# A change to a kernel

A Trainium2 kernel in raw Bass. Each change is traced through the code before it is run; then its result is given, and at the end why.

## The inputs

From the reference program:

~~~python
D_MODEL = 1024
BATCH = 1
SEQ = 512
DEPTH = 1
MIX_WIDTH = D_MODEL
MOBA_HEADS = 4
MOBA_WIDTH = MIX_WIDTH // 4
MOBA_DH = MOBA_WIDTH // MOBA_HEADS
MOBA_BLOCK = 256
MOBA_TOPK = 3
MOBA_Q_CHUNK = 16
MLSTM_HEADS = 4
MLSTM_WIDTH = MIX_WIDTH // 2
MLSTM_DV = MLSTM_WIDTH // MLSTM_HEADS
MLSTM_DQK = MLSTM_DV // 2
MLSTM_CHUNK = 64
MLSTM_CONV = 4
NSA_HEADS = 4
NSA_WIDTH = MIX_WIDTH - MOBA_WIDTH - MLSTM_WIDTH
NSA_DH = NSA_WIDTH // NSA_HEADS
NSA_CMP_LEN = 32
NSA_CMP_STRIDE = 16
NSA_CMP_HIDDEN = 256
NSA_SEL_BLOCK = 64
NSA_TOPN = 8
NSA_WINDOW = 512
NSA_Q_CHUNK = 64
D_FF = 4 * D_MODEL
NORM_EPS = 1e-6
NEG_INF = -1e30
IN_SPLITS = (
    MOBA_WIDTH, MOBA_WIDTH, MOBA_WIDTH,
    MLSTM_HEADS * MLSTM_DQK, MLSTM_HEADS * MLSTM_DQK,
    MLSTM_WIDTH, MLSTM_WIDTH,
    MLSTM_HEADS, MLSTM_HEADS,
    NSA_WIDTH,
    NSA_DH, NSA_DH, NSA_DH, NSA_DH, NSA_DH, NSA_DH,
    3 * NSA_HEADS,
)
D_IN = sum(IN_SPLITS)
kernel_name = 'hybrid_moba_mlstm_nsa_trunk'
def setup_inputs(seed: int = 0) -> dict:
    key = jax.random.key(seed)
    ks = jax.random.split(key, 14)
    f32 = jnp.float32
    def normal(k, shape, scale):
        return jax.random.normal(k, shape, f32) * scale
    qk_width = 2 * MLSTM_HEADS * MLSTM_DQK
    i_bias = normal(ks[5], (DEPTH, MLSTM_HEADS), 0.1)
    f_bias = jnp.linspace(3.0, 6.0, MLSTM_HEADS, dtype=f32)[None, :] + normal(ks[6], (DEPTH, MLSTM_HEADS), 0.1)
    return {
        'x': normal(ks[0], (BATCH, SEQ, D_MODEL), 1.0),
        'norm_g': 1.0 + normal(ks[1], (DEPTH, 4, D_MODEL), 0.02),
        'w_in': normal(ks[2], (DEPTH, D_MODEL, D_IN), D_MODEL ** -0.5),
        'mlstm_conv_w': normal(ks[3], (DEPTH, MLSTM_CONV, qk_width), MLSTM_CONV ** -0.5),
        'mlstm_conv_b': normal(ks[4], (DEPTH, qk_width), 0.02),
        'mlstm_gate_b': jnp.stack([i_bias, f_bias], axis=1),
        'nsa_cmp_pe': normal(ks[7], (DEPTH, 2, NSA_CMP_LEN, NSA_DH), 0.02),
        'nsa_cmp_w1': normal(ks[8], (DEPTH, 2, NSA_CMP_LEN * NSA_DH, NSA_CMP_HIDDEN), (NSA_CMP_LEN * NSA_DH) ** -0.5),
        'nsa_cmp_w2': normal(ks[9], (DEPTH, 2, NSA_CMP_HIDDEN, NSA_DH), NSA_CMP_HIDDEN ** -0.5),
        'head_g': 1.0 + normal(ks[10], (DEPTH, MIX_WIDTH), 0.02),
        'w_out': normal(ks[11], (DEPTH, MIX_WIDTH, D_MODEL), MIX_WIDTH ** -0.5),
        'w_mlp1': normal(ks[12], (DEPTH, D_MODEL, D_FF), D_MODEL ** -0.5),
        'w_mlp2': normal(ks[13], (DEPTH, D_FF, D_MODEL), D_FF ** -0.5),
    }
def setup_inputs(seed=0):
    import zlib
    import numpy as np
    out = dict(_drawn_inputs(seed))
    spreads = {}
    factors = {'mlstm_conv_b': 7.032, 'nsa_cmp_pe': 5.116, 'head_g': 3.844}
    for name, (base, spread) in spreads.items():
        noise = np.random.default_rng([zlib.crc32(name.encode()), seed]).standard_normal(out[name].shape)
        drawn = base * np.exp(spread * noise) if base else spread * noise
        out[name] = jnp.asarray(drawn.astype(out[name].dtype))
    for name, factor in factors.items():
        out[name] = (out[name] * factor).astype(out[name].dtype)
    return out
~~~

## The kernel

This version passes the check below. Parts that the changes do not touch are left out, as marked.

~~~python
from contextlib import ExitStack
import concourse.bass as bass
from concourse import mybir
ALU = mybir.AluOpType
ACT = mybir.ActivationFunctionType
AX = mybir.AxisListType
F32 = mybir.dt.float32
F32R = mybir.dt.float32r
BF16 = mybir.dt.bfloat16
I32 = mybir.dt.int32
P = 128
SEQ = 512
D = 1024
NT = SEQ // P
NC = D // P
DH = 64
DV = 128
HEADS = 4
FF = 4 * D
# ... lines 20 to 22 left out
NCMP = (SEQ - CMP_LEN) // CMP_STRIDE + 1
NP_ = NCMP + 1
MQ, MK, MV, LQ, LK, LV, LO, LI, LF, NQ, KC, VC, KSL, VSL, KWN, VWN, NG, DIN = (
    0, 256, 512, 768, 1024, 1280, 1792, 2304, 2308, 2312, 2568, 2632, 2696, 2760, 2824, 2888, 2952, 2964)
# ... lines 27 to 44 stand in the diff
NU = NT * len(PAIRS)
ML_UNITS = [(p, i) for p in range(2) for i in range(NT)]
ML_BANK = [2, 0]
S_BANK = [2, 3, 0, 1, 7]
# ... lines 49 to 61 left out
PRODUCTS = [(0, 2, True), (3, 4, True), (4, 2, False), (6, 4, False), (5, 2, False), (2, 4, True), (1, 2, False)]
# ... lines 63 to 77 left out
SLOT = {s: n for n, s in enumerate(SLOTS)}
SLOT0 = C_MLP - (C_WO - C_CMP)
def by_sums(n):
    return SLOTS[n][0] == "down" and SLOTS[n][1] < LAST and SLOTS[n][2] in SUM_SLOTS
POOL_SLOTS = [n for n in range(1, len(SLOTS)) if not by_sums(n)]
SUMS = [n for n in range(len(SLOTS)) if by_sums(n)]
def ring_slot(c):
# ... lines 85 to 91 stand in the diff
def split_no(c):
    return c if c < C_CMP else c - (C_WO - C_CMP)
def build(nc, x, norm_g, w_in, conv_w, conv_b, gate_b, cmp_pe, cmp_w1, cmp_w2, head_g, w_out, w1, w2, out):
    ctx = ExitStack()
    with ctx:
        base = (nc.sbuf_base + 63) // 64 * 64
        cursor = [base]
        def at(name, shape, dt, offset):
            return nc.alloc_sbuf_tensor_at(name, shape, dt, offset=offset)
        def put(name, shape, dt):
            size = 2 if dt == BF16 else 4
            for d in shape[1:]:
                size *= d
            size = (size + 63) // 64 * 64
            cursor[0] += size
            return at(name, shape, dt, cursor[0] - size)
        raw = [put(f"raw{r}", [P, CHUNK], F32) for r in range(RAW)]
        ring_h = [put(f"ring_h{r}", [P, CHUNK], F32R) for r in range(3)]
        ring_l = [put(f"ring_l{r}", [P, CHUNK], F32R) for r in range(3)]
        o_xt = cursor[0]
        xT_h = put("xT_h", [P, NC, SEQ], F32R)
        xT_l = put("xT_l", [P, NC, SEQ], F32R)
# ... lines 114 to 117 left out
        xres = put("xres", [P, NT, D], F32)
        gain_a = put("gain_a", [P, D], F32)
        ident = put("ident", [P, P], F32)
        zero1 = put("zero1", [P, 1], F32)
        eps1 = put("eps1", [P, 1], F32)
        stat = put("stat", [P, 256], F32)
# ... lines 124 to 150 left out
        lv1 = at("lv1", [P, NT, HEADS, DV + 1], F32, o_a)
# ... lines 152 to 155 left out
        o_m = o_a + 32896
        mqT = at("mqT", [P, 2, SEQ], F32, o_m)
        mkT = at("mkT", [P, 2, SEQ], F32, o_m + 4096)
        nqT = at("nqT", [P, 2, SEQ], F32, o_m + 8192)
        gain_b = at("gain_b", [P, D], F32, o_m + 8192)
        mq_lo, mk_lo = at("mq_lo", [P, 2, SEQ], F32R, o_m), at("mk_lo", [P, 2, SEQ], F32R, o_m + 4096)
        nk_lo = at("nk_lo", [P, 2, SEQ], F32R, o_m + 12288)
        kselT = at("kselT", [P, SEQ], F32, o_m + 12288)
        kwinT = at("kwinT", [P, SEQ], F32, o_m + 14336)
        zB = at("zB", [P, NT, BN], F32, o_m + 16384)
        hid = at("hid", [P, NT, HEADS, DV + 1], F32, o_m + 22848)
        mq_st = at("mq_st", [P, HEADS, SEQ], F32R, o_m + 22848)
        o_p = o_m + 31104
        probs = at("probs", [P, 3, SEQ], F32, o_p)
# ... lines 170 to 175 stand in the diff
        ysq = at("ysq", [P, SEQ], F32, o_p + 10240)
        junk = at("junk", [P, D], F32, o_p + 8192)
        o_r = o_p + 12288
        g_row = at("g_row", [HEADS, 3, SEQ], F32, o_r)
        m_split = at("m_split", [HEADS, 2, SEQ], F32R, o_r)
        nq_lo = at("nq_lo", [P, 2, SEQ], F32R, o_r)
        mk_st = [at("mk_st0", [P, 2, SEQ], F32R, o_m + 8192), at("mk_st1", [P, 2, SEQ], F32R, o_r)]
        mk_odd = [at("mk_odd0", [P, SEQ], F32R, o_cg), at("mk_odd1", [P, SEQ], F32R, o_r + 4096)]
        junk_w = at("junk_w", [P, D], F32, o_m)
# ... lines 185 to 200 left out
        ps = ctx.enter_context(nc.psum_tensor("ps", [P, 8, 512], F32))
        SS_X, SS_ML, SS_NSA, SS_MB, SS_O, SS_X1, SS_Y = 0, 4, 20, 36, 52, 56, 60
        R_X, R_ML, R_NSA, R_MB, R_O, R_X1, R_Y = 68, 72, 88, 104, 120, 124, 128
        NMAX, RSUM, WK, ROOT = 132, 180, 228, 244
        BASE = 4
        def half_rows(m):
            return slice(DH * m, DH * m + DH)
# ... lines 208 to 211 left out
        def block_of(grid_, odd, i, j):
            if odd:
                return grid_[:, i, j, :]
            up = slice(i.start + 1, i.stop + 1) if isinstance(i, slice) else i + 1
            return grid_[:, j, up, :]
        def sem(name):
# ... lines 218 to 224 stand in the diff
        mq_hi, mq_lo_ready, mk_hi, mk_lo_ready = (sem(n) for n in ("mq_hi", "mq_lo_ready", "mk_hi", "mk_lo_ready"))
        nq_in, mk_in, mq_in = sem("nq_in"), [sem("mk_in0"), sem("mk_in1")], [sem("mq_in0"), sem("mq_in1")]
        ml_in = [sem("ml_in0"), sem("ml_in1")]
        dup_in = sem("dup_in")
        stored = sem("stored")
        consts = sem("consts")
        hi_done, lo_done = sem("hi_done"), sem("lo_done")
        part_used, cmp_used = sem("part_used"), sem("cmp_used")
        x_sq, hn_ready, xt_done, xh_ready, xl_ready = (sem(n) for n in
                                                      ("x_sq", "hn_ready", "xt_done", "xh_ready", "xl_ready"))
        lo_first = sem("lo_first")
# ... lines 236 to 238 left out
        job_done = sem("job_done")
        read_v, read_a = sem("read_v"), sem("read_a")
# ... lines 241 to 265 left out
        sum_ready, sum_lo = sem("sum_ready"), sem("sum_lo")
        down_done, acc_ready, y_sq, res_ready = sem("down_done"), sem("acc_ready"), sem("y_sq"), sem("res_ready")
        base_ready = sem("base_ready")
        yg_ready = sem("yg_ready")
# ... lines 270 to 276 stand in the diff
                return job_done, {C_B + 1: J_B + 4, C_LQ: J_CONV + 2, C_LK: J_CONV + 4, C_LO + 1: J_LO + 4,
                                  C_KVS: J_KS + 1, C_NQ: J_NQ + 2, C_LV + 1: J_LV + 4, C_MQ: J_MQ + 2,
                                  C_MK: J_MK + 2}[c]
            return wo_done, {C_WO + 2: 7, C_WO + 3: 8}[c]
        def slot_free(n):
            if n < 8:
                return released(C_WO + n // 2)
# ... lines 284 to 337 left out
        def size(c):
            n = chunk_parts(c)[0]
            return n * (4 if n > 256 else 8)
        def grid(t, c):
            n = chunk_parts(c)[0]
            return t[:, 0:size(c)].rearrange("p (k n) -> p k n", n=n)
        block = ctx.enter_context(nc.Block())
        @block.sync
        def _(sp):
            def load_chunk(c):
                if c == C_CMP + 2:
                    sp.wait_ge(silu_done, 4)
                elif c == C_CMP + 3:
                    pass
                elif C_WO <= c < C_WO + RAW:
                    sp.wait_ge(cmp_used, c - C_WO + 1)
                elif c >= RAW:
# ... lines 355 to 360 stand in the diff
                for j, ((n0, n), src) in enumerate(parts):
                    if C_CMP <= c < C_WO:
                        dst = view[DH * j:DH * j + DH, :, :]
                    elif C_WO <= c:
                        kk = src.shape[1]
                        dst = view[:, k0:k0 + kk, :]
                        k0 += kk
                    else:
                        dst = view[:, :, n0:n0 + n]
                    sp.dma_start(dst, src).then_inc(raw_in[raw_slot(c)], 16)
# ... lines 371 to 377 stand in the diff
            load_x(2)
            load_x(3)
            sp.dma_start(rows[0:16, :], conv_w[0].rearrange("k (c p) -> (k c) p", p=P)).then_inc(small_in, 16)
            sp.dma_start(rows[16:20, :], conv_b[0].rearrange("(c p) -> c p", p=P)).then_inc(small_in, 16)
            sp.dma_start(rows[20:28, :], head_g[0].rearrange("(c p) -> c p", p=P)).then_inc(small_in, 16)
            sp.dma_start(pe_rows[:].rearrange("l (j d) -> l j d", j=2), cmp_pe[0].rearrange("j l d -> l j d")).then_inc(small_in, 16)
            with nc.allow_non_contiguous_dma(reason="eight gate biases"):
                sp.dma_start(gb[:], gate_b[0].rearrange("j h -> h j")).then_inc(small_in, 16)
            load_chunk(2)
            for s in range(2):
                sp.dma_start(w2k[:, :, s, :], cmp_w2[0, 0].rearrange("(t p) d -> p t d", p=P)).then_inc(small_in, 16)
            sp.dma_start(w2v[:], cmp_w2[0, 1].rearrange("(t p) d -> p t d", p=P)).then_inc(small_in, 16)
            for c in CHUNK_ORDER[3:]:
                if c == C_WO:
                    sp.wait_ge(hn_ready, NT)
                    sp.dma_start(gain_a[:], norm_g[0, 1:2, :].to_broadcast([P, D])).then_inc(gain1_in, 16)
                if c == C_WO + 2:
                    for h in range(HEADS):
                        p, m = divmod(h, 2)
                        sp.wait_ge(nq_lo_ready, h + 1)
                        sp.dma_start(nq_st[half_rows(1 - m), h, :].bitcast(F32), nq_lo[half_rows(m), p, :].bitcast(F32)).then_inc(nq_in, 16)
                load_chunk(c)
            def load_up(q):
                if q < 2:
                    sp.wait_ge(lo_done, split_no(C_MLP - 2 + q) + 1)
                else:
                    for j in range(2):
                        sp.wait_ge(*slot_low(SLOT["up", 2 * (q - 2) + j]))
                sp.dma_start(raw[q % 2][:].rearrange("p (k n) -> p k n", k=8),
                             w1[0, :, 2 * P * q:2 * P * (q + 1)].rearrange("(k p) n -> p k n", p=P)).then_inc(raw_in[q % 2], 16)
            def load_down(b):
                if b == 0:
                    sp.wait_ge(hmt_done, 2 * NT)
                else:
                    sp.wait_ge(*slot_low(SLOT["down", b - 1, 5]))
                    sp.wait_ge(*slot_low(SLOT["down", b - 1, 4]))
                    sp.wait_ge(sum_ready, 4 * b)
                src = w2[0, 512 * b:512 * b + 512, :].rearrange("(q f p) n -> p q f n", q=2, f=2)
                for j in range(2):
                    dst, part = (raw_d[:, j], src[:, j]) if b == LAST else (raw_d[:, :, j], src[:, :, j])
                    sp.dma_start(dst.rearrange("p a n c -> p a (n c)"), part).then_inc(d_in[j], 16)
            for kind, h in MB_ORDER:
                p, m = divmod(h, 2)
                if kind == "k":
                    sp.wait_ge(mk_hi, h + 1)
                    sp.dma_start(mk_st[p][half_rows(1 - m), m, :].bitcast(F32),
                                 mk_st[p][half_rows(m), m, :].bitcast(F32)).then_inc(mk_in[p], 16)
                    if m == 1:
                        sp.wait_ge(mk_lo_ready, 2 * p + 2)
# ... lines 427 to 429 left out
                else:
                    sp.wait_ge(mq_lo_ready, h + 1)
# ... lines 432 to 434 left out
            sp.wait_ge(s_done, 2 * NU)
            sp.dma_start(gain_b[:], norm_g[0, 2:3, :].to_broadcast([P, D])).then_inc(gain2_in, 16)
# ... lines 437 to 445 left out
            sp.wait_ge(*slot_low(SLOT["down", LAST - 1, 2]))
            sp.dma_start(gain_a[:], norm_g[0, 3:4, :].to_broadcast([P, D])).then_inc(gain3_in, 16)
            for t in range(NT):
                for k, half in enumerate((1, 0)):
                    sp.wait_ge(res_ready, 2 * t + k + 1)
                    h0 = 512 * half
                    sp.dma_start(out[0, t * P:(t + 1) * P, h0:h0 + 512], xres[:, t, h0:h0 + 512]).then_inc(stored, 16)
            sp.wait_ge(stored, 16 * 2 * NT)
        def raw_full(c):
            return 16 * sum(len(chunk_parts(k)[1]) for k in range(c + 1) if raw_slot(k) == raw_slot(c))
        @block.gpsimd
        def _(pool):
            nc.gpsimd.memset(ident[:], 0.0).then_inc(consts, 1)
# ... lines 459 to 480 left out
            def low_half(c):
                pool.wait_ge(hi_done, split_no(c) + 1)
# ... lines 483 to 491 left out
            def nq_low(h):
                r = half_rows(h % 2)
                pool.wait_ge(nq_hi, h + 1)
                nc.gpsimd.tensor_tensor(nq_lo[r, h // 2, :], nqT[r, h // 2, :], nq_st[r, h, :].bitcast(F32),
                                        ALU.subtract).then_inc(nq_lo_ready, 1)
                pool.wait_ge(nq_lo_ready, h + 1)
            for h in range(HEADS):
                if h == 2:
                    pool.wait_ge(job_done, J_MB + HEADS)
# ... lines 501 to 530 left out
            pool.wait_ge(lo_done, split_no(C_WO) + 2)
# ... lines 532 to 551 left out
            nc.gpsimd.tensor_tensor(yn, yn, rn, ALU.mult).then_inc(nsa_y, 1)
            for n in POOL_SLOTS:
                pool.wait_ge(hi_done, SLOT0 + n + 1)
# ... lines 555 to 558 left out
                nc.gpsimd.tensor_tensor(slot(ring_l, n), slot_source(n), slot(ring_h, n).bitcast(F32),
                                        ALU.subtract).then_inc(lo_done, 1)
            pool.wait_ge(gain3_in, 16)
            for t in range(NT):
                pool.wait_ge(acc_ready, PER_STRASSEN * LAST + 2 * t + 1)
                nc.gpsimd.tensor_tensor(yg[:, t, :], y[:, t, 0:512], gain_a[:, 0:512], ALU.mult).then_inc(yg_ready, 1)
        @block.scalar
        def _(act):
            def high_half(c):
                act.wait_ge(raw_in[c % RAW], raw_full(c))
                if c == C_WO + 3:
                    act.wait_ge(ml_o, len(ML_UNITS))
                elif c >= 3:
                    act.wait_ge(*released(ring_previous(c)))
                n, r = size(c), ring_slot(c)
                nc.scalar.activation(ring_h[r][:, 0:n], raw[c % RAW][:, 0:n], ACT.Copy).then_inc(hi_done, 1)
            act.wait_ge(eps_set, 1)
            nc.scalar.activation(stat[:, ROOT + 8:ROOT + 9], eps1[:], ACT.Sqrt)
            def root(ss, r, beside=eps1[:]):
                nc.scalar.activation(stat[:, r:r + 1], stat[:, ss:ss + 1], ACT.Sqrt, scale=1.0 / D,
                                     bias=beside).then_inc(root_done, 1)
            def x_root(t):
                act.wait_ge(x_in[t], 16)
                nc.scalar.activation(junk[:], xres[:, t, :], ACT.Square,
                                     accum_out=stat[:, SS_X + t:SS_X + t + 1]).then_inc(x_sq, 1)
# ... lines 584 to 606 stand in the diff
                    act.wait_ge(params_ready, 1)
                nc.scalar.activation(qkT[:, n, :], ps[:, (J_CONV + n) % 8, :], ACT.Identity,
                                     scale=cols[:, 12 + n:13 + n], bias=cols[:, 16 + n:17 + n]).then_inc(conv_lin, 1)
            def conv_sigmoid(n):
                act.wait_ge(conv_acc, n + 1)
                nc.scalar.activation(sig[:, n % 2, :], qkT[:, n, :], ACT.Sigmoid).then_inc(conv_sig, 1)
            for n in range(4):
                conv_linear(n)
# ... lines 615 to 630 stand in the diff
            nc.scalar.activation(g_row[:, 0, :], g_row[:, 0, :], ACT.Exp, scale=-1.0).then_inc(lf_step, 1)
            act.wait_ge(lf_step, 2)
            nc.scalar.activation(g_row[:, 0, :], g_row[:, 0, :], ACT.Ln, bias=1.0).then_inc(lf_ready, 1)
            act.wait_ge(job_done, J_KV + 1)
            act.wait_ge(params_ready, 2)
            nc.scalar.activation(blk[:, :, NCMP], peT[:], ACT.Copy).then_inc(blk_ready, 1)
            for a in range(2):
                src = ps[:, J_KV % 8, :].rearrange("p (n b) -> p b n", b=16)[:, :, a:a + NCMP]
                last = nc.scalar.activation(blk[:, 16 * a:16 * a + 16, 0:NCMP], src, ACT.Copy)
                last.then_inc(read_a if a else blk_ready, 1)
            act.wait_ge(job_done, J_KS + 1)
            nc.scalar.activation(kselT[0:DH, :], ps[0:DH, J_KS % 8, :], ACT.Copy).then_inc(ks_ready, 1)
            nc.scalar.activation(kwinT[DH:P, :], ps[DH:P, J_KS % 8, :], ACT.Copy).then_inc(read_a, 1)
            act.wait_ge(ks_ready, 1)
# ... lines 645 to 652 stand in the diff
            act.wait_ge(job_done, J_GC + 1)
# ... lines 654 to 660 stand in the diff
                nc.scalar.activation(mqT[:, p, :], ps[:, (J_MQ + p) % 8, :], ACT.Copy, scale=DH ** -0.5).then_inc(read_a, 1)
            act.wait_ge(job_done, J_MK + 2)
            act.wait_ge(dup_in, 32)
            for k, keys_ in enumerate((kselT, kwinT)):
                nc.scalar.activation(nk_st[:, k, :], keys_[:], ACT.Copy).then_inc(nk_hi, 1)
            def nq_high(h):
                r = half_rows(h % 2)
                nc.scalar.activation(nq_st[r, h, :], nqT[r, h // 2, :], ACT.Copy).then_inc(nq_hi, 1)
            act.wait_ge(gcol_ready, 1)
            for h in range(HEADS):
                if h == 2:
                    act.wait_ge(read_a, reads(J_NQ + 1)[1])
                    nq_high(0)
                    nq_high(1)
                act.wait_ge(job_done, J_MB + h + 1)
# ... lines 676 to 680 left out
                act.wait_ge(read_a, reads(J_MB + h)[1])
                nc.scalar.activation(zero1[:], zero1[:], ACT.Copy).then_inc(w_exp, 1)
            nq_high(2)
            nq_high(3)
            def ml_evict(u):
                p, i = ML_UNITS[u]
                act.wait_ge(ml_o, u + 1)
                nc.scalar.activation(hid[:, i, 2 * p:2 * p + 2, :],
                                     ps[:, 7 - u % 2, :].rearrange("p (m d) -> p m d", m=2)[:, :, 0:DV + 1],
                                     ACT.Copy).then_inc(ml_used, 1)
            def ml_squares(u):
                p, i = ML_UNITS[u]
                act.wait_ge(ml_used, u + 1)
                for m in range(2):
# ... lines 695 to 698 left out
                    nc.scalar.activation(junkb[:, 0:DV], hid[:, i, h, 0:DV], ACT.Square,
                                         accum_out=stat[:, c:c + 1]).then_inc(ml_ss, 1)
            def moba_high(n):
# ... lines 702 to 704 left out
                if kind == "k":
                    if h == 0:
                        act.wait_ge(cs_done, 1)
                        act.wait_ge(read_v, reads(J_MK + 1)[1])
                    if h == 2:
                        act.wait_ge(co_done, 2)
                    nc.scalar.activation(mk_st[p][r, m, :], mkT[r, p, :], ACT.Copy).then_inc(mk_hi, 1)
                else:
                    if h == 0:
                        act.wait_ge(ml_y, 2)
                        act.wait_ge(read_a, reads(J_MQ + 1)[1])
                    nc.scalar.activation(mq_st[r, h, :], mqT[r, p, :], ACT.Copy).then_inc(mq_hi, 1)
            for u in range(len(ML_UNITS)):
# ... lines 718 to 722 left out
                if u == 3:
                    act.wait_ge(kv_cmp, 1)
                    nc.scalar.activation(kcT[:], ps[:, 4, 0:NP_], ACT.Copy).then_inc(kc_ready, 1)
# ... lines 726 to 734 left out
            def exp(s):
# ... lines 736 to 739 left out
                nc.scalar.activation(probs[:, s % 3, 0:w], ps[:, S_BANK[s % 5], 0:w], ACT.Exp,
                                     bias=stat[:, NMAX + s:NMAX + s + 1],
                                     accum_out=stat[:, RSUM + s:RSUM + s + 1]).then_inc(p_ready, 1)
            def copy_t(u):
# ... lines 744 to 747 left out
                nc.scalar.activation(block_of(pT[:, g % 2], 1, i, slice(0, i + 1)),
                                     ps[:, 5, 0:(i + 1) * P].rearrange("p (j q) -> p j q", q=P), ACT.Copy).then_inc(pt_a, 1)
            def copy_o(g):
# ... lines 751 to 753 left out
                nc.scalar.activation(oT[:], ps[:, O_BANK[g], :], ACT.Copy).then_inc(ot_ready, 1)
# ... lines 755 to 850 left out
            def a_high(q):
# ... lines 852 to 854 left out
                nc.scalar.activation(a_h[:, q % 2, 0:3], squares_of(q)[:, 1:4, :], ACT.Copy).then_inc(ah_ready, 1)
            def a_sum_high(q):
                nc.scalar.activation(a_h[:, q % 2, 3:7], a_sum[q % 2][:], ACT.Copy).then_inc(sh_ready, 1)
# ... lines 858 to 915 left out
            for f in range(FB):
                nc.scalar.activation(last_h[:, f, :], ps[:, up_bank(FB * LAST + f), :], ACT.Copy).then_inc(ah_ready, 1)
            for j in range(4):
                down_high(LAST, j)
            for t in range(NT):
                for e in range(2):
# ... lines 922 to 925 left out
                    nc.scalar.activation(raw[0][:, 0:512], y[:, t, 512 * e:512 * e + 512], ACT.Square,
                                         accum_out=stat[:, cc:cc + 1]).then_inc(y_sq, 1)
# ... lines 928 to 931 left out
        def _(dve):
# ... lines 933 to 942 left out
            def rsqrt_step(r):
                v, a, yv = wide[:, 0:16], wide[:, 16:32], stat[:, r:r + 16]
                link(nc.vector.tensor_tensor(a, yv, yv, ALU.mult))
                link(nc.vector.tensor_tensor(a, a, v, ALU.mult))
                return nc.vector.scalar_tensor_tensor(yv, a, 1.5, yv, ALU.add, ALU.mult)
# ... lines 948 to 952 left out
            def rsqrt1(ss, r, root, n, offset=-0.5 * EPS):
                v, a, yv = stat[:, WK:WK + 1], stat[:, WK + 8:WK + 9], stat[:, r:r + 1]
                dve.wait_ge(root_done, n)
                link(nc.vector.tensor_scalar(v, stat[:, ss:ss + 1], -0.5 / D, offset, ALU.mult, ALU.add))
                link(nc.vector.reciprocal(yv, stat[:, root:root + 1]))
# ... lines 958 to 993 stand in the diff
            dve.wait_ge(params_t, 1)
            nc.vector.tensor_copy(cols[:], ps[:, PARAM_BANK, 0:28]).then_inc(params_ready, 1)
            nc.vector.tensor_copy(peT[:], ps[:, PARAM_BANK, 64:96]).then_inc(params_ready, 1)
            def silu(n):
                dve.wait_ge(conv_sig, n + 1)
                nc.vector.scalar_tensor_tensor(qkT[:, n, :], qkT[:, n, :], 1.0 if n < 2 else DH ** -0.5,
                                               sig[:, n % 2, :], ALU.mult, ALU.mult).then_inc(silu_done, 1)
            for n in range(4):
                dve.wait_ge(conv_lin, n + 1)
                for back in (1, 2, 3):
# ... lines 1004 to 1008 left out
                    else:
                        ins.then_inc(read_v, 1)
                dve.wait_ge(read_v, reads(J_CONV + n)[1])
                nc.vector.tensor_copy(stat[:, WK:WK + 1], stat[:, WK:WK + 1]).then_inc(conv_acc, 1)
# ... lines 1013 to 1020 left out
            dve.wait_ge(job_done, J_LI + 1)
            nc.vector.scalar_tensor_tensor(g_row[:, 1, :], ps[0:HEADS, J_LI % 8, :], gb[:, 0:1], g_row[:, 0, :],
                                           ALU.add, ALU.subtract).then_inc(read_v, 1)
            dve.wait_ge(read_v, reads(J_LI)[1])
            link(nc.vector.tensor_tensor_scan(g_row[:, 2, :], g_row[:, 1, :], g_row[:, 1, :], 0.0, ALU.max, ALU.max))
            nc.vector.tensor_tensor(g_row[:, 0, :], g_row[:, 0, :], g_row[:, 2, :], ALU.add).then_inc(read_v, 1)
            dve.wait_ge(consts, 2)
            nc.vector.tensor_reduce(fold[:], ident[:].rearrange("p (g n) -> p n g", n=NP_), AX.X, ALU.add
                                    ).then_inc(fold_ready, 1)
            dve.wait_ge(job_done, J_GC + 1)
# ... lines 1031 to 1040 stand in the diff
            for k, keys_ in enumerate((kselT, kwinT)):
                dve.wait_ge(nk_hi, k + 1)
                nc.vector.tensor_tensor(nk_lo[:, k, :], keys_[:], nk_st[:, k, :].bitcast(F32), ALU.subtract).then_inc(nk_lo_ready, 1)
            dve.wait_ge(job_done, J_H + 1)
            for j in range(2):
                last = nc.vector.tensor_copy(hsb[:, j, :], ps[:, CMP_BANK[j], 0:CMP_HID])
            last.then_inc(read_v, 1)
            dve.wait_ge(job_done, J_H + 2)
            nc.vector.tensor_copy(cg[:, 0], ps[:, HT_BANK, 0:4 * NP_].rearrange("p (t n) -> p t n", t=2)).then_inc(read_v, 1)
            def gelu():
                dve.wait_ge(read_v, READER.count("v"))
# ... lines 1052 to 1056 left out
                nc.vector.tensor_tensor(cg[:, 2], cg[:, 2], cg[:, 1], ALU.mult).then_inc(gelu_arg, 1)
# ... lines 1058 to 1091 left out
            def cmp_probs():
# ... lines 1093 to 1098 left out
                nc.vector.tensor_tensor(cv, cv, wide[:, 32:48].rearrange("p (a o) -> p a o", o=1).to_broadcast([P, 16, NP_]),
                                        ALU.mult).then_inc(cs_ready, 1)
# ... lines 1101 to 1115 left out
            for u, (p, i) in enumerate(ML_UNITS):
                w = (i + 1) * P
                for m in range(2):
# ... lines 1119 to 1123 left out
                    nc.vector.tensor_tensor(probsT[:, s % 3, 0:w].rearrange("p (j t) -> p j t", t=P),
                                            ps[:, ML_BANK[u % 2] + m, 0:w].rearrange("p (j t) -> p j t", t=P),
                                            block_of(W[:, h // 2], h % 2, i, slice(0, i + 1)), ALU.mult).then_inc(ml_p, 1)
# ... lines 1127 to 1310 left out
            def a_low(q):
# ... lines 1312 to 1315 left out
                nc.vector.tensor_tensor(a_l[:, q % 2, 3:7], a_sum[q % 2][:], a_h[:, q % 2, 3:7].bitcast(F32),
                                        ALU.subtract).then_inc(al_ready, 1)
# ... lines 1318 to 1334 left out
            def b_sum_low(b, k):
                n = SLOT["down", b, SUM_SLOTS[k]]
                dve.wait_ge(hi_done, SLOT0 + n + 1)
                nc.vector.tensor_tensor(slot(ring_l, n), slot_source(n), slot(ring_h, n).bitcast(F32),
                                        ALU.subtract).then_inc(sum_lo, 1)
# ... lines 1340 to 1358 left out
            for b in range(LAST):
# ... lines 1360 to 1377 left out
                for k in range(7):
# ... lines 1379 to 1391 left out
                    if b == LAST - 1 and 1 <= k <= 4:
                        f = k - 1
                        dve.wait_ge(ah_ready, 2 * LAST + f + 1)
                        nc.vector.tensor_tensor(last_l[:, f, :], ps[:, up_bank(FB * LAST + f), :], last_h[:, f, :].bitcast(F32),
                                                ALU.subtract).then_inc(al_ready, 1)
# ... lines 1397 to 1405 left out
        def _(pe):
            def mm3(o, sh, sl, mh, ml, start, stop):
                nc.tensor.matmul(o, sh, mh, start=start, stop=False)
                nc.tensor.matmul(o, sh, ml, start=False, stop=False)
                return nc.tensor.matmul(o, sl, mh, start=False, stop=stop)
            def bank_free(n):
                if n >= 8:
                    pe.wait_ge(*reads(n - 8))
            def chunk(c):
                pe.wait_ge(lo_done, split_no(c) + 1)
                if c in SHARED:
                    pe.wait_ge(lo_first, SHARED.index(c) + 1)
                r = ring_slot(c)
                return grid(ring_h[r], c), grid(ring_l[r], c)
# ... lines 1420 to 1437 stand in the diff
                        elif t == NT - 1:
                            last.then_inc(part_used, 1)
                        if q == 0 and t < NT - 1:
                            x_transposes(t + 1)
            def token_group(j0, c0, n):
                for q in range(2):
                    wh, wl = chunk(c0 + q)
                    for t in range(NT):
                        if q == 0:
                            bank_free(j0 + t)
                        for k in range(4):
                            kk = 4 * q + k
                            last = mm3(ps[:, (j0 + t) % 8, 0:n], xT_h[:, kk, t * P:(t + 1) * P], xT_l[:, kk, t * P:(t + 1) * P],
                                       wh[:, k, :], wl[:, k, :], kk == 0, kk == NC - 1)
                        if q == 1:
                            last.then_inc(job_done, 1)
                        elif t == NT - 1:
                            last.then_inc(part_used, 1)
            def feature_group(j0, c):
# ... lines 1457 to 1477 stand in the diff
                    last = nc.tensor.transpose(ps[0:HEADS, job % 8, t * P:(t + 1) * P], zB[:, t, b0:b0 + HEADS], ident[:])
                last.then_inc(job_done, 1)
            feature_group(J_KV, C_KVS)
            feature_group(J_NQ, C_NQ)
            bank_free(J_GC)
            pe.wait_ge(read_v, reads(J_LF)[1])
            for k, r in enumerate((1, 0)):
                for t in range(NT):
# ... lines 1486 to 1492 stand in the diff
                bank_free(J_MB + h)
                if h == 0:
                    pe.wait_ge(m_ready, 2)
                nc.tensor.matmul(ps[:, (J_MB + h) % 8, :], sel[:, h, :], m_split[:, 0, :], start=True, stop=False)
                nc.tensor.matmul(ps[:, (J_MB + h) % 8, :], sel[:, h, :], m_split[:, 1, :], start=False, stop=True).then_inc(job_done, 1)
            pe.wait_ge(*reads(J_MQ))
            pe.wait_ge(*reads(J_MQ + 1))
            pe.wait_ge(blk_ready, 2)
            pe.wait_ge(*reads(J_KV))
            for q in range(4):
                c = C_CMP + q
                pe.wait_ge(raw_in[raw_slot(c)], raw_full(c))
# ... lines 1505 to 1512 left out
                last.then_inc(job_done if q == 3 else cmp_used, 1)
# ... lines 1514 to 1523 left out
            def ml_values(u):
                p, i = ML_UNITS[u]
                pe.wait_ge(ml_p, 2 * u + 2)
                if u == 1:
                    pe.wait_ge(*reads(J_MB + HEADS - 1))
# ... lines 1529 to 1560 left out
            pe.wait_ge(*reads(J_MK + 1))
            pe.wait_ge(*reads(J_MB))
            ml_scores(0)
            pe.wait_ge(*reads(J_MB + 1))
            pe.wait_ge(read_v, reads(J_H)[1])
# ... lines 1566 to 1571 left out
            last.then_inc(job_done, 1)
# ... lines 1573 to 1677 left out
            def project(t, half, k_lo, k_hi):
                for k in range(k_lo, k_hi):
                    kset, kk = divmod(k, 4)
                    wh, wl = grid(ring_h[ring_slot(C_WO + 2 * kset + half)], C_WO), grid(ring_l[ring_slot(C_WO + 2 * kset + half)], C_WO)
# ... lines 1682 to 1734 left out
            def up_part(f, t0, t1):
                wh, wl = mlp_slot(SLOT["up", f])
# ... lines 1737 to 1744 left out
            def product(b, k, s, wh, wl):
                a, _, fresh = PRODUCTS[k]
# ... lines 1747 to 1757 left out
            def down(b):
                pe.wait_ge(al_ready, 2 * b + 2)
                for k in range(7):
                    wh, wl = mlp_slot(SLOT["down", b, k])
                    for s in range(2):
                        product(b, k, s, wh, wl)
            def down_last():
                slots = [mlp_slot(SLOT["down", LAST, j]) for j in range(4)]
                pe.wait_ge(al_ready, 2 * LAST + FB)
                for t in range(NT):
                    if t >= 2:
                        pe.wait_ge(acc_ready, PER_STRASSEN * (LAST - 1) + (12 if t == 2 else 14))
                    for e in range(2):
                        for f in range(FB):
                            wh, wl = slots[2 * e + f // 2]
# ... lines 1773 to 1808 left out
~~~

## The check

Each version is built for the chip and then run in the instruction-level simulator with its race detector on. The run must end, and the outputs must be finite and agree with the reference within bounds. A version can fail by a data race, a semaphore race, a deadlock, NaN or inf, wrong values, a read of memory that it has not written, or a refusal by the build. The simulator fills memory that was never written with NaN and refuses most reads of bytes that still belong to an earlier tile. The race detector takes semaphore waits and drains, with what follows from them, as order. Queue order serves between TensorE's matmuls and transposes, except in the row-tile case below; on another engine it does not order a compute instruction's write after an earlier compute instruction's read, whatever the distance. It also counts as data races, when nothing orders them, two engines on one PSUM bank and 32-partition quadrant, reads included; two matmuls from different row tiles of one tiling mode into one bank and quadrant; and two Pool instructions in which different Q7 cores both read or both write the same 16 partitions, the cores being counted from each operand's start partition. A wait on an engine's compute instruction covers its earlier compute instructions. Most reads of SBUF or PSUM bytes last written under another tensor's name are refused, padding included.

## Change 1, to the kernel above

~~~diff
--- before.py
+++ after.py
@@ -27,18 +27,19 @@
 BV, BS, BW, BG, BI, BF, BN = 0, 256, 320, 384, 396, 400, 404
 CHUNK = 2048
 RAW = 2
-C_B, C_LQ, C_LK, C_LO, C_KVS, C_NQ, C_LV, C_MQ, C_MK, C_CMP, C_WO, C_MLP = 0, 2, 3, 4, 6, 7, 8, 10, 11, 12, 16, 20
+C_LV, C_B, C_LQ, C_LK, C_LO, C_KVS, C_NQ, C_MQ, C_MK, C_CMP, C_WO, C_MLP = 0, 2, 4, 5, 6, 8, 9, 10, 11, 12, 16, 20
 FB = 4
 NB = FF // P // FB
-J_B, J_CONV, J_LO, J_LI, J_LF, J_KV, J_KS, J_NQ, J_GC, J_LV, J_MQ, J_MK, J_MB, J_H = (
-    0, 4, 8, 12, 13, 14, 15, 16, 18, 19, 23, 25, 27, 31)
+J_LV, J_B, J_CONV, J_LO, J_LI, J_LF, J_KV, J_KS, J_NQ, J_GC, J_MQ, J_MK, J_MB, J_H = (
+    0, 4, 8, 12, 16, 17, 18, 19, 20, 22, 23, 25, 27, 31)
 NJOB = 33
 HT_BANK = 4
-PARAM_BANK = 7
-READER = "vvvv" "vvvv" "aaaa" "v" "v" "a" "a" "aa" "a" "vvvv" "aa" "vv" "aaaa" "vv"
+PARAM_BANK = 3
+X_BANK = [4, 2, 4, 6]
+READER = "vvvv" "vvvv" "vvvv" "aaaa" "v" "v" "a" "a" "aa" "a" "aa" "vv" "aaaa" "vv"
 K_ORDER = [2, 3, 4, 5, 6, 7, 0, 1]
 PAIRS = [("sel", 0), ("sel", 1), ("win", 0), ("win", 1), ("moba", 0), ("moba", 1)]
-SHARED = (0, 1)
+SHARED = ()
 CHUNK_ORDER = [*range(C_MQ), C_CMP + 2, C_CMP + 3, *range(C_MQ, C_CMP + 2), *range(C_WO, C_MLP)]
 CMP_BANK = [7, 0]
 N_NSA = 4
@@ -85,7 +86,7 @@
     return c % 3 if c < C_CMP else [1, 2, 0, 3][(c - C_WO) % 4]
 def ring_previous(c):
     if C_WO <= c < C_WO + 3:
-        return [C_MQ, C_MK, C_LV + 1][c - C_WO]
+        return [C_MQ, C_MK, C_NQ][c - C_WO]
     return c - 3 if c < C_CMP else c - 4
 def raw_slot(c):
     return {C_CMP + 2: 2, C_CMP + 3: 3}.get(c, c % RAW)
@@ -170,6 +171,8 @@
         probsT = at("probsT", [P, 3, SEQ], F32, o_p + 6144)
         sig = at("sig", [P, 2, SEQ], F32, o_p)
         oT = at("oT", [P, SEQ], F32, o_p + 6144)
+        ones_row = at("ones_row", [1, P], F32, o_p)
+        xf = at("xf", [P, NC, P], F32, o_m + 4096)
         blk = at("blk", [P, CMP_LEN, NP_], F32, o_p + 8192)
         raw += [at("raw2", [P, CHUNK], F32, o_p), at("raw3", [P, CHUNK], F32, o_m + 22848)]
         work = at("work", [P, SEQ], F32, o_p + 8192)
@@ -218,7 +221,9 @@
             return ctx.enter_context(nc.semaphore(name))
         x_in = [sem(f"x_in{t}") for t in range(NT)]
         small_in = sem("small_in")
-        gain0_in = sem("gain0_in")
+        gain0_in, gain0_wide, ones_set = sem("gain0_in"), sem("gain0_wide"), sem("ones_set")
+        first_y, first_t, first_used = sem("first_y"), sem("first_t"), sem("first_used")
+        xf_low, xf_high = sem("xf_low"), sem("xf_high")
         gain1_in, gain2_in, gain3_in = sem("gain1_in"), sem("gain2_in"), sem("gain3_in")
         raw_in = [sem(f"raw_in{r}") for r in range(RAW + 2)]
         nq_hi, nq_lo_ready, nk_hi, nk_lo_ready = (sem(n) for n in ("nq_hi", "nq_lo_ready", "nk_hi", "nk_lo_ready"))
@@ -270,7 +275,7 @@
         def reads(n):
             return (read_v if READER[n] == "v" else read_a), READER[:n + 1].count(READER[n])
         def released(c):
-            inside = [C_B, C_LO, C_LV, C_WO, C_WO + 1]
+            inside = [C_LV, C_B, C_LO, C_WO, C_WO + 1]
             if c in inside:
                 return part_used, inside.index(c) + 1
             if c < C_WO:
@@ -355,6 +360,10 @@
                     sp.wait_ge(lo_done, split_no(c - RAW) + 1)
                     if c - RAW in SHARED and raw_slot(c) < RAW:
                         sp.wait_ge(lo_first, SHARED.index(c - RAW) + 1)
+                    if c == 2:
+                        sp.wait_ge(first_used, 1)
+                    if c == 3:
+                        sp.wait_ge(job_done, J_LV + 1)
                 view = grid(raw[raw_slot(c)], c)
                 parts = chunk_parts(c)[1]
                 k0 = 0
@@ -371,7 +380,6 @@
             def load_x(t):
                 sp.dma_start(xres[:, t, :], x[0, t * P:(t + 1) * P, :]).then_inc(x_in[t], 16)
             load_x(0)
-            sp.dma_start(gain_a[:], norm_g[0, 0:1, :].to_broadcast([P, D])).then_inc(gain0_in, 16)
             load_chunk(0)
             load_x(1)
             load_chunk(1)
@@ -584,23 +592,30 @@
                 act.wait_ge(x_sq, t + 1)
                 root(SS_X + t, ROOT + t)
             def x_high(t):
-                act.wait_ge(xt_done, t + 1)
+                if t:
+                    act.wait_ge(xt_done, t)
+                else:
+                    act.wait_ge(first_t, 2)
                 for b in range(2):
                     nc.scalar.activation(xT_h[:, 4 * b:4 * b + 4, t * P:(t + 1) * P],
-                                         ps[:, 2 * t + b, :].rearrange("p (c q) -> p c q", c=4),
+                                         ps[:, X_BANK[t] + b, :].rearrange("p (c q) -> p c q", c=4),
                                          ACT.Copy).then_inc(xh_ready, 1)
+            act.dma_start(gain_a[0:1, :], norm_g[0, 0:1, :]).then_inc(gain0_in, 16)
             x_root(0)
+            act.wait_ge(first_t, 1)
+            nc.scalar.activation(xf[:, 0:4, :], ps[:, X_BANK[0], :].rearrange("p (c q) -> p c q", c=4), ACT.Copy).then_inc(xf_low, 1)
+            x_root(1)
             high_half(0)
             x_high(0)
-            x_root(1)
             high_half(1)
+            x_high(1)
             x_root(2)
-            x_high(1)
             x_root(3)
             x_high(2)
             high_half(2)
             x_high(3)
-            high_half(3)
+            for c in (3, 4, 5, 6):
+                high_half(c)
             def conv_linear(n):
                 act.wait_ge(job_done, J_CONV + n + 1)
                 if n == 0:
@@ -615,16 +630,15 @@
                 if n >= 1:
                     conv_sigmoid(n - 1)
                 if n == 1:
-                    high_half(4)
+                    high_half(7)
             conv_sigmoid(3)
-            high_half(5)
-            act.wait_ge(read_v, J_B + NT)
+            act.wait_ge(*reads(J_B + NT - 1))
             nc.scalar.activation(gt[:], zB[:, :, BG:BG + 12], ACT.Sigmoid).then_inc(gates_ready, 1)
-            high_half(6)
+            high_half(8)
             for t in range(NT):
                 act.wait_ge(job_done, J_LO + t + 1)
                 nc.scalar.activation(y[:, t, 256:768], ps[:, (J_LO + t) % 8, :], ACT.Sigmoid).then_inc(read_a, 1)
-            high_half(7)
+            high_half(9)
             act.wait_ge(job_done, J_LF + 1)
             nc.scalar.activation(g_row[:, 0, :], ps[0:HEADS, J_LF % 8, :], ACT.Abs, bias=gb[:, 1:2]).then_inc(lf_step, 1)
             act.wait_ge(lf_step, 1)
@@ -645,8 +659,7 @@
             act.dma_start(kselT[DH:P, :], kselT[0:DH, :]).then_inc(dup_in, 16)
             act.wait_ge(read_a, reads(J_KS)[1])
             act.dma_start(kwinT[0:DH, :], kwinT[DH:P, :]).then_inc(dup_in, 16)
-            high_half(8)
-            high_half(9)
+            high_half(10)
             for p in range(2):
                 act.wait_ge(job_done, J_NQ + p + 1)
                 nc.scalar.activation(nqT[:, p, :], ps[:, (J_NQ + p) % 8, :], ACT.Copy, scale=DH ** -0.5).then_inc(read_a, 1)
@@ -654,7 +667,6 @@
             nc.scalar.activation(gcol[:].rearrange("p t h -> p (t h)"), ps[:, J_GC % 8, 0:16], ACT.Copy).then_inc(gcol_ready, 1)
             nc.scalar.activation(emc[:].rearrange("p t h -> p (t h)"), ps[:, J_GC % 8, 16:32], ACT.Exp,
                                  scale=-1.0).then_inc(read_a, 1)
-            high_half(10)
             high_half(11)
             for p in range(2):
                 act.wait_ge(job_done, J_MQ + p + 1)
@@ -958,36 +970,41 @@
                 link(nc.vector.scalar_tensor_tensor(a, yv, v, yv, ALU.mult, ALU.mult))
                 return nc.vector.scalar_tensor_tensor(yv, a, 1.5, yv, ALU.add, ALU.mult)
             nc.vector.memset(eps1[:], EPS).then_inc(eps_set, 1)
+            nc.vector.memset(ones_row[:], 1.0).then_inc(ones_set, 1)
             link(nc.vector.memset(lv1[:, :, :, DV:DV + 1], 1.0))
             def normalise(t):
                 link(rsqrt1(SS_X + t, R_X + t, ROOT + t, t + 1))
                 if t == 0:
-                    dve.wait_ge(gain0_in, 16)
-                nc.vector.scalar_tensor_tensor(y[:, t, :], xres[:, t, :], stat[:, R_X + t:R_X + t + 1], gain_a[:],
-                                               ALU.mult, ALU.mult).then_inc(hn_ready, 1)
-            def chunk_low(c):
-                dve.wait_ge(hi_done, split_no(c) + 1)
-                n = size(c) // 2
-                r = ring_slot(c)
-                nc.vector.tensor_tensor(ring_l[r][:, 0:n], raw[c % RAW][:, 0:n], ring_h[r][:, 0:n].bitcast(F32),
-                                        ALU.subtract).then_inc(lo_first, 1)
+                    dve.wait_ge(gain0_wide, 1)
+                    for b in range(2):
+                        n = slice(512 * b, 512 * b + 512)
+                        nc.vector.scalar_tensor_tensor(y[:, 0, n], xres[:, 0, n], stat[:, R_X:R_X + 1], ps[:, 6 + b, :],
+                                                       ALU.mult, ALU.mult).then_inc(hn_ready if b else first_y, 1)
+                else:
+                    nc.vector.scalar_tensor_tensor(y[:, t, :], xres[:, t, :], stat[:, R_X + t:R_X + t + 1],
+                                                   ps[:, 6:8, :].rearrange("p b n -> p (b n)"),
+                                                   ALU.mult, ALU.mult).then_inc(hn_ready, 1)
             def x_low(t):
                 for b in range(2):
                     dve.wait_ge(xh_ready, 2 * t + b + 1)
                     nc.vector.tensor_tensor(xT_l[:, 4 * b:4 * b + 4, t * P:(t + 1) * P],
-                                            ps[:, 2 * t + b, :].rearrange("p (c q) -> p c q", c=4),
+                                            ps[:, X_BANK[t] + b, :].rearrange("p (c q) -> p c q", c=4),
                                             xT_h[:, 4 * b:4 * b + 4, t * P:(t + 1) * P].bitcast(F32),
                                             ALU.subtract).then_inc(xl_ready, 1)
             normalise(0)
-            chunk_low(0)
+            dve.wait_ge(first_t, 2)
+            nc.vector.tensor_copy(xf[:, 4:8, :], ps[:, X_BANK[0] + 1, :].rearrange("p (c q) -> p c q", c=4)).then_inc(xf_high, 1)
+            normalise(1)
             x_low(0)
-            normalise(1)
-            chunk_low(1)
+            x_low(1)
             normalise(2)
-            x_low(1)
             normalise(3)
             x_low(2)
             x_low(3)
+            for t in range(NT):
+                dve.wait_ge(job_done, J_LV + t + 1)
+                nc.vector.tensor_copy(lv1[:, t, :, 0:DV], ps[:, (J_LV + t) % 8, :].rearrange("p (h d) -> p h d", h=HEADS)
+                                      ).then_inc(read_v, 1)
             for t in range(NT):
                 dve.wait_ge(job_done, J_B + t + 1)
                 nc.vector.tensor_copy(zB[:, t, :], ps[:, (J_B + t) % 8, 0:BN]).then_inc(read_v, 1)
@@ -1031,10 +1048,6 @@
             nc.vector.tensor_copy(m_split[:, 0, :], g_row[:, 2, :]).then_inc(m_ready, 1)
             dve.wait_ge(m_ready, 1)
             nc.vector.tensor_tensor(m_split[:, 1, :], g_row[:, 2, :], m_split[:, 0, :].bitcast(F32), ALU.subtract).then_inc(m_ready, 1)
-            for t in range(NT):
-                dve.wait_ge(job_done, J_LV + t + 1)
-                nc.vector.tensor_copy(lv1[:, t, :, 0:DV], ps[:, (J_LV + t) % 8, :].rearrange("p (h d) -> p h d", h=HEADS)
-                                      ).then_inc(read_v, 1)
             for p in range(2):
                 dve.wait_ge(job_done, J_MK + p + 1)
                 nc.vector.tensor_copy(mkT[:, p, :], ps[:, (J_MK + p) % 8, :]).then_inc(read_v, 1)
@@ -1420,18 +1433,42 @@
             def x_transposes(t):
                 pe.wait_ge(hn_ready, t + 1)
                 for c in range(NC):
-                    last = nc.tensor.transpose(ps[:, 2 * t + c // 4, (c % 4) * P:(c % 4) * P + P], y[:, t, c * P:(c + 1) * P], ident[:])
+                    last = nc.tensor.transpose(ps[:, X_BANK[t] + c // 4, (c % 4) * P:(c % 4) * P + P], y[:, t, c * P:(c + 1) * P], ident[:])
                 last.then_inc(xt_done, 1)
+            def warm(n):
+                for _ in range(n):
+                    nc.tensor.transpose(ps[:, 0, 0:P], ident[:], ident[:])
             def first_group():
                 pe.wait_ge(consts, 2)
-                x_transposes(0)
-                for t in range(NT):
+                warm(8)
+                pe.wait_ge(ones_set, 1)
+                pe.wait_ge(gain0_in, 16)
+                for b in range(2):
+                    last = nc.tensor.matmul(ps[:, 6 + b, :], ones_row[:], gain_a[0:1, 512 * b:512 * b + 512], start=True, stop=True)
+                last.then_inc(gain0_wide, 1)
+                warm(3)
+                for b in range(2):
+                    pe.wait_ge(hn_ready if b else first_y, 1)
+                    for c in range(4):
+                        last = nc.tensor.transpose(ps[:, X_BANK[0] + b, c * P:c * P + P], y[:, 0, (4 * b + c) * P:(4 * b + c + 1) * P], ident[:])
+                    last.then_inc(first_t, 1)
+                for q in range(2):
+                    pe.wait_ge(xf_high if q else xf_low, 1)
+                    pe.wait_ge(raw_in[q], raw_full(C_LV + q))
+                    w = grid(raw[q], C_LV + q)
+                    for k in range(4):
+                        last = nc.tensor.matmul(ps[:, J_LV % 8, :], xf[:, 4 * q + k, :], w[:, k, :], start=(q == 0 and k == 0),
+                                                stop=(q == 1 and k == 3))
+                    last.then_inc(job_done if q else first_used, 1)
+                    if q == 0:
+                        x_transposes(1)
+                for t in range(1, NT):
                     pe.wait_ge(xl_ready, 2 * t + 2)
                     for q in range(2):
-                        wh, wl = chunk(C_B + q)
+                        wh, wl = chunk(C_LV + q)
                         for k in range(4):
                             kk = 4 * q + k
-                            last = mm3(ps[:, (J_B + t) % 8, 0:BN], xT_h[:, kk, t * P:(t + 1) * P], xT_l[:, kk, t * P:(t + 1) * P],
+                            last = mm3(ps[:, (J_LV + t) % 8, :], xT_h[:, kk, t * P:(t + 1) * P], xT_l[:, kk, t * P:(t + 1) * P],
                                        wh[:, k, :], wl[:, k, :], kk == 0, kk == NC - 1)
                         if q == 1:
                             last.then_inc(job_done, 1)
@@ -1457,21 +1494,23 @@
                 wh, wl = chunk(c)
                 for j in range(2):
                     bank_free(j0 + j)
-                    if j0 + j == PARAM_BANK:
+                    if j0 + j == J_CONV + PARAM_BANK:
                         pe.wait_ge(params_ready, 2)
                     for k in range(NC):
                         last = mm3(ps[:, (j0 + j) % 8, :], wh[:, k, j * P:(j + 1) * P], wl[:, k, j * P:(j + 1) * P],
                                    xT_h[:, k, :], xT_l[:, k, :], k == 0, k == NC - 1)
                     last.then_inc(job_done, 1)
             first_group()
+            token_group(J_B, C_B, BN)
             pe.wait_ge(consts, 13)
             pe.wait_ge(small_in, 16 * 8)
+            pe.wait_ge(*reads(J_LV + PARAM_BANK))
             nc.tensor.transpose(ps[:, PARAM_BANK, 0:28], rows[:], ident[0:28, 0:28])
             nc.tensor.transpose(ps[:, PARAM_BANK, 64:96], pe_rows[:], ident[0:32, 0:32]).then_inc(params_t, 1)
             feature_group(J_CONV, C_LQ)
             feature_group(J_CONV + 2, C_LK)
             token_group(J_LO, C_LO, 512)
-            pe.wait_ge(read_v, J_B + NT)
+            pe.wait_ge(*reads(J_B + NT - 1))
             for job, b0 in ((J_LI, BI), (J_LF, BF)):
                 bank_free(job)
                 for t in range(NT):
@@ -1486,7 +1525,6 @@
                     c = 16 * k + HEADS * t
                     last = nc.tensor.transpose(ps[:, J_GC % 8, c:c + HEADS], g_row[:, r, t * P:(t + 1) * P], ident[0:HEADS, 0:HEADS])
             last.then_inc(job_done, 1)
-            token_group(J_LV, C_LV, 512)
             feature_group(J_MQ, C_MQ)
             feature_group(J_MK, C_MK)
             for h in range(HEADS):
~~~

### Trace

1. Hunks, in order.
- Constants: LV becomes chunks 0-1 and jobs 0-3. B is jobs 4-7, CONV 8-11, LO 12-15, LI/LF 16/17, KV 18, KS 19, NQ 20-21, GC 22. MQ and later jobs stay at 23 and up. PARAM_BANK=3, X_BANK=[4,2,4,6], SHARED=().
- `ring_previous`: the C_WO+2 predecessor becomes C_NQ.
- Tensors: `ones_row` at o_p, `xf` at o_m+4096 (4096 bytes).
- Semaphores: gain0_wide, ones_set, first_y, first_t, first_used, xf_low, xf_high.
- `released`: list reordered.
- SP: two waits before chunks 2 and 3; the broadcast gain load is removed.
- ACT: one-row gain load, xf low copy, reordered `high_half` and `x_high`.
- DVE: ones memset, normalise from PSUM banks 6-7, xf high copy, LV reads first, `chunk_low` removed.
- PE: warm transposes, gain outer product, a plain F32 product for token tile 0, LV first, then B.

2. Job numbering. READER has 4+4+4+4+1+1+1+1+2+1+2+2+4+2 = 33 entries, which is NJOB. DVE reads LV (1-4), B (5-8), conv (9-12), then LI. The gate sigmoid waits `*reads(J_B + NT - 1)`, read_v 8, which is right. ACT reads LO, KV, KS, NQ, GC, MQ in READER's order. This closes.

3. Ring. LV is chunks 0-1, B 2-3, LQ 4, LK 5, LO 6-7, KVS 8, NQ 9, MQ 10, MK 11.
- `high_half(3)` waits released(0) = part_used 1, given by PE at t=3, q=0 of the first group.
- `high_half(6)` waits released(3) = job_done 8, and B needs only chunks 2 and 3.
- `high_half(7)` waits job_done J_CONV+2=10, already required by `conv_linear(1)`.
- `high_half(9)` waits part_used 3, given in LO.
- `high_half(11)` waits released(8) = job_done 20, the KS job.
- Slots for C_WO, +1, +2 are 1, 2, 0, and chunks 10, 11, 9 occupy 1, 2, 0. No cycle appears here.

4. Could raw[0] or raw[1] be refilled under the F32 product? PE waits `raw_full(C_LV + q)`, reads raw[q], and increments first_used (q=0) or job_done (q=1). SP waits `first_used, 1` before chunk 2 and job_done 1 before chunk 3, besides lo_done. These waits also keep the next raw_in increments away from PE's wait. Closed. Pool's `low_half` body is left out; nothing printed shows whether it takes all of a chunk once SHARED is empty, though PE's lo_first wait is gone consistently.

5. Gain. ones_row is written by the DVE memset (ones_set) and gain_a[0:1] by ACT's DMA (gain0_in 16). PE waits both, then writes banks 6 and 7; each output is 512 fp32, exactly one bank. DVE waits gain0_wide. Its two-bank read in normalise(1) has one PSUM tensor input, and the Trainium skill's page on advanced details allows one instruction to read several banks. The later gain_a DMA waits hn_ready 4, which follows PE's reads through gain0_wide. `sig` overwrites ones_row only after conv jobs 8 and 9. Closed.

6. Memory moves. xf covers o_m+4096 to 8192, as mkT does; mkT is written after the MK jobs, after xf's reads by job_done. lv1 is now filled earlier, but its ones column was already memset at the start, so its region had to survive from there. Other aliases lie in omitted lines.

7. Transpose banks, over time.
- Tile 0: PE fills bank 4 (first_t 1), then bank 5 (first_t 2).
- Tile 1: banks 2 and 3, after hn_ready 2; x_high(1) waits xt_done 1, which is the first increment because tile 0 no longer gives one.
- Tile 2: banks 4 and 5, issued after `xl_ready, 2 * t + 2` = 4 at t=1. x_low(0) has therefore read both banks, after x_high(0).
- Tile 3: banks 6 and 7, after hn_ready 4, so all gain reads are over.
- LV jobs 2 and 3 write banks 2 and 3, after x_low(1), covered by xl_ready 4.
- B jobs 4-7 write banks 4-7 after xl_ready 8.
PE's writes are ordered against the readers.

8. Are the readers ordered against each other? The check counts reads of one bank and quadrant by two engines. For ordinary x_high/x_low pairs, DVE waits `xh_ready, 2 * t + b + 1` before reading `X_BANK[t] + b`; ACT has finished that bank and may be only on the next. Safe.
Tile 0 has two extra reads. ACT's xf low copy reads bank 4 after first_t 1; DVE's next bank 4 read is x_low(0) b=0, after xh_ready 1, which covers that earlier ACT instruction.
DVE's extra read is:
`dve.wait_ge(first_t, 2)` then `nc.vector.tensor_copy(xf[:, 4:8, :], ps[:, X_BANK[0] + 1, :]...)`, bank 5, all 128 partitions.
ACT's x_high(0) is `act.wait_ge(first_t, 2)` followed by b=0 on bank 4 and b=1 on `X_BANK[t] + b` = bank 5, all 128 partitions.

9. Does anything order those two bank 5 reads? Before x_high(0), ACT waits for eps_set 1, x_in[0], x_sq 1, first_t 1, x_in[1], x_sq 2, raw_in[0] for chunk 0, and first_t 2. The eps_set increment is on DVE's eps1 memset, ahead of the copy, the x_sq increments are ACT's own, x_in and raw_in come from SP's initial loads, and first_t comes from PE. The latest DVE event behind first_t 2 is hn_ready 1, the second half of normalise(0), which precedes the DVE copy. `high_half(0)` has no released wait, as c < 3.
In the other direction, DVE's last wait before its copy is first_t 2, which says nothing of xh_ready. Its first xh_ready wait is in x_low(0), later.
xf_high is awaited only by PE. ACT's first wait that implies the copy is xt_done 1 in x_high(1), through hn_ready 2, and that comes after x_high(0). The reads are unordered.

10. Would they be harmless as reads? The Trainium skill's PSUM page says ScalarE and VectorE reads of one bank and quadrant at once raise PSUM_COLLISION, whichever columns they touch, and may return wrong data. ACT usually reaches its read later, after x_root(1)'s square and the 2048-column high_half(0), but that is duration, not a wait.

11. Params, briefly: PARAM_BANK 3 is written after `reads(J_LV + PARAM_BANK)`, and job 11 waits params_ready 2. Warm transposes touch bank 0 before any other use, and the first LV matmul has start=True. tile 0 uses full F32 operands on both sides, so its single product needs no split. None of these fails.

12. Weighing: counts, ring order, buffer reuse and PE writes hold on the printed lines. The one fault is on every schedule in terms of ordering: DVE's xf high copy and ACT's x_high(0) b=1 both read PSUM bank 5 with nothing but first_t 2 before each. The forecast is a data race of the PSUM bank kind, met in the first tile. The residual doubt is whether the detector flags unordered reads that do not overlap in time.

Verdict before the run: it fails with a data race (chance of passing: 14 in 100).

### Result

The version failed with a data race.

~~~text
PsumBankConflict: PSUM bank conflict (core 0): Activation READ(ps) and the earlier DVE READ(ps) both use PSUM bank 5, partitions 0-31, and nothing orders them: the earlier instruction is DVE instruction #10 and engine Activation is only synchronized with DVE instructions through #9.
Prior Instruction I-1701 : DVE TensorCopy wait:S[first_t]>=2 out=[dt.float32@xf_115_set+512:[[1024, 128], [1, 512]]] in=[dt.float32@ps_set+2560:[[4096, 128], [1, 512]]]  update:S[xf_high]++1
Current Instruction I-637 : ACT Activation out=[dt.float32r@xT_h_57_set+2048:[[4096, 128], [512, 4], [1, 128]]] in=[dt.float32@ps_set+2560:[[4096, 128], [1, 512]], 0, 1, 0] func=ActivationFunctionType.Copy  update:S[xh_ready]++1
~~~

## Why change 1 failed

Another version passed the same check. Against the failing version:

~~~diff
--- before.py
+++ after.py
@@ -597,6 +597,8 @@
                 else:
                     act.wait_ge(first_t, 2)
                 for b in range(2):
+                    if t == 0 and b == 1:
+                        act.wait_ge(xf_high, 1)
                     nc.scalar.activation(xT_h[:, 4 * b:4 * b + 4, t * P:(t + 1) * P],
                                          ps[:, X_BANK[t] + b, :].rearrange("p (c q) -> p c q", c=4),
                                          ACT.Copy).then_inc(xh_ready, 1)
~~~

The rule comes from the message and from the Trainium skill's PSUM page: two engines on one PSUM bank and 32-partition quadrant need an order between them, even when both only read.

PE increments `first_t` to 2 after filling bank 5, which is `X_BANK[0] + 1`. That value releases two readers. DVE runs `nc.vector.tensor_copy(xf[:, 4:8, :], ps[:, X_BANK[0] + 1, :]...)` (I-1701). ACT, after its own `act.wait_ge(first_t, 2)`, reads bank 4 at b=0 and bank 5 at b=1 in `x_high(0)` (I-637). The DVE work behind `first_t` 2 ends with the second half of `normalise(0)`, which fits the message's #9. The copy is #10, and only PE waited for its `xf_high`.

In the kernel before the change DVE read a transposed x bank only in `x_low`, behind `dve.wait_ge(xh_ready, 2 * t + b + 1)`. That wait still stands, but the new copy comes ahead of it.

The repair, `if t == 0 and b == 1: act.wait_ge(xf_high, 1)`, puts ACT's read after the copy's completion. This is a cure. It adds no cycle, because the copy needs nothing from `x_high(0)`.

A chip would be exposed too: the skill page measured ScalarE and VectorE reads that overlap in one bank and quadrant as raising `PSUM_COLLISION`, mostly with wrong data. Whether these two reads would overlap in time was not run.

The trace in hindsight. Steps 8 and 9 decided it: they named bank 5, both readers and the shared release `first_t` 2, and showed that only PE awaited `xf_high`. The message's pair and its "only synchronized with DVE instructions through #9" match.



The doubt in step 12, whether the detector flags reads that need not overlap in time, is settled: it does. Step 10's remark that ACT "usually reaches its read later" was a timing estimate. Step 4's point on Pool's `low_half` and step 6's on other aliases rested on left-out lines; the passing version meets no fault there in the simulator.

To carry over. When a change adds a second reader of a PSUM bank on another engine, list every read of that bank and find a semaphore wait between each pair of engines; a shared wait on the producer orders neither reader against the other.
